# A change to a kernel

A Trainium2 kernel in raw Bass. Each change is traced through the code before it is run; then its result is given, and at the end why.

## The inputs

From the reference program:

~~~python
D_MODEL = 1024
BATCH = 1
SEQ = 256
DEPTH = 2
DEC_BATCH = 8
DEC_SEQ = 1
PAST_LEN = 1024
PAGE_SIZE = 128
N_POOL_LAYERS = (DEPTH + 1) // 2
N_NSA_LAYERS = DEPTH // 2
POOL_WINDOWS = (2, 4, 8, 16)
N_POOL_GROUPS = len(POOL_WINDOWS)
POOL_GROUP = D_MODEL // N_POOL_GROUPS
POOL_BUF = max(POOL_WINDOWS) - 1
N_HEADS = 16
HEAD_DIM = D_MODEL // N_HEADS
N_KV_HEADS = 4
GQA = N_HEADS // N_KV_HEADS
CMP_BLOCK = 32
SLC_BLOCK = 64
SLC_TOPK = 16
WINDOW = 512
Q_BLOCK = 64
N_BRANCH = 3
KV_W = N_KV_HEADS * HEAD_DIM
Q_W = N_HEADS * HEAD_DIM
NSA_IN_COLS = Q_W + 6 * KV_W + N_BRANCH * N_HEADS
FORCE_BONUS = 1000.0
D_FF = 3584
N_EXPERTS = 8
TOP_K = 2
EPS = 1e-6
NEG = -1e30
kernel_name = 'pool_nsa_hybrid_decode_step'
_drawn_inputs = setup_inputs
def setup_inputs(seed: int = 0) -> dict:
    key = jax.random.key(seed)
    k = jax.random.split(key, 24)
    f32 = jnp.float32
    n_pages = PAST_LEN // PAGE_SIZE
    n_used = DEC_BATCH * n_pages
    n_phys = n_used + n_used // 4
    win_buf = min(WINDOW, PAST_LEN)
    def nrm(kk, shape, s):
        return jax.random.normal(kk, shape, f32) * s
    page_table = jax.random.permutation(k[5], n_phys)[:n_used].astype(jnp.int32).reshape(DEC_BATCH, n_pages)
    return {
        'x_prompt': nrm(k[0], (BATCH, SEQ, D_MODEL), 1.0),
        'x_sample': nrm(k[1], (DEC_BATCH, DEC_SEQ, D_MODEL), 1.0),
        'state_pool': nrm(k[2], (N_POOL_LAYERS, DEC_BATCH, POOL_BUF, D_MODEL), 1.0),
        'cache_kv': nrm(k[3], (N_NSA_LAYERS, n_phys, PAGE_SIZE, 4, N_KV_HEADS, HEAD_DIM), 1.0),
        'state_win': nrm(k[4], (N_NSA_LAYERS, DEC_BATCH, win_buf, 2, N_KV_HEADS, HEAD_DIM), 1.0),
        'page_table': page_table,
        'norm_mix': 1.0 + nrm(k[6], (DEPTH, D_MODEL), 0.05),
        'w_pool': nrm(k[7], (N_POOL_LAYERS, N_POOL_GROUPS, POOL_GROUP, POOL_GROUP), POOL_GROUP ** -0.5),
        'pool_scale': 0.5 + nrm(k[8], (N_POOL_LAYERS, D_MODEL), 0.05),
        'w_nsa_in': nrm(k[9], (N_NSA_LAYERS, D_MODEL, NSA_IN_COLS), D_MODEL ** -0.5),
        'w_cmp_k': (1.0 + nrm(k[10], (N_NSA_LAYERS, CMP_BLOCK, N_KV_HEADS), 0.1)) / CMP_BLOCK,
        'w_cmp_v': (1.0 + nrm(k[11], (N_NSA_LAYERS, CMP_BLOCK, N_KV_HEADS), 0.1)) / CMP_BLOCK,
        'w_nsa_out': nrm(k[12], (N_NSA_LAYERS, Q_W, D_MODEL), Q_W ** -0.5),
        'norm_ffn': 1.0 + nrm(k[13], (DEPTH, D_MODEL), 0.05),
        'w_ffn_gate': nrm(k[14], (N_POOL_LAYERS, D_MODEL, D_FF), D_MODEL ** -0.5),
        'w_ffn_up': nrm(k[15], (N_POOL_LAYERS, D_MODEL, D_FF), D_MODEL ** -0.5),
        'w_ffn_down': nrm(k[16], (N_POOL_LAYERS, D_FF, D_MODEL), D_FF ** -0.5),
        'w_router': nrm(k[17], (N_NSA_LAYERS, D_MODEL, N_EXPERTS), D_MODEL ** -0.5),
        'w_moe_gate': nrm(k[18], (N_NSA_LAYERS, N_EXPERTS, D_MODEL, D_FF), D_MODEL ** -0.5),
        'w_moe_up': nrm(k[19], (N_NSA_LAYERS, N_EXPERTS, D_MODEL, D_FF), D_MODEL ** -0.5),
        'w_moe_down': nrm(k[20], (N_NSA_LAYERS, N_EXPERTS, D_FF, D_MODEL), D_FF ** -0.5),
        'norm_final': 1.0 + nrm(k[21], (D_MODEL,), 0.05),
    }
def setup_inputs(seed=0):
    import zlib
    import numpy as np
    out = dict(_drawn_inputs(seed))
    spreads = {}
    factors = {'w_cmp_k': 8.0, 'w_cmp_v': 6.163}
    for name, (base, spread) in spreads.items():
        noise = np.random.default_rng([zlib.crc32(name.encode()), seed]).standard_normal(out[name].shape)
        drawn = base * np.exp(spread * noise) if base else spread * noise
        out[name] = __import__('jax').numpy.asarray(drawn.astype(out[name].dtype))
    for name, factor in factors.items():
        out[name] = (out[name] * factor).astype(out[name].dtype)
    return out
~~~

## The kernel

This version passes the check below. Parts that the changes do not touch are left out, as marked.

~~~python
from contextlib import ExitStack
import numpy as np
import concourse.bass as bass
from concourse import mybir
F32 = mybir.dt.float32
I32 = mybir.dt.int32
ALU = mybir.AluOpType
ACT = mybir.ActivationFunctionType
AX = mybir.AxisListType.X
P = 128
D = 1024
NC = D // P
TP = 256
TS = 8
T = TP + TS
# ... lines 16 to 19 left out
NH, NKV, GQA, HD = 16, 4, 4, 64
KVW = NKV * HD
QW = NH * HD
PAST = 1024
PAGE = 128
NPAGE = PAST // PAGE
CMP = 32
NCMP_P = TP // CMP
NCMP_D = PAST // CMP
# ... lines 29 to 35 left out
FG = 512
NG = DFF // FG
FS = FG // P
NSLOT = 7
TILE = NC * FG
# ... lines 41 to 43 left out
EXPERT_TILES = 3 * NG
USES_BEFORE = 4
SLOPES = np.exp2(-8.0 * np.arange(1, NH + 1, dtype=np.float32) / NH).astype(np.float32)
def constants():
# ... lines 48 to 64 left out
    kp, g, k2 = np.arange(2)[:, None, None], np.arange(4)[None, :, None], np.arange(2)[None, None, :]
# ... lines 66 to 85 left out
def const_columns():
    at, cols = 0, {}
# ... lines 88 to 91 left out
class Steps:
    def __init__(self, eng, sem):
        self.eng, self.sem, self.n, self.per, self.it = eng, sem, 0, 0, None
    def __call__(self, ins):
        ins.then_inc(self.sem, 1)
        self.n += 1
    def settle(self):
        if self.it is None:
            self.eng.wait_ge(self.sem, self.n)
        else:
            self.eng.wait_ge(self.sem, self.it * self.per + self.n)
    def loop(self, it, per):
        self.it, self.per, self.start = it, per, self.n
# ... lines 105 to 111 left out
def build(nc, x_prompt, x_sample, state_pool, cache_kv, state_win, page_table, norm_mix, w_pool, pool_scale,
# ... lines 113 to 117 left out
    with ctx:
        def sb(name, shape, dt=F32):
            return ctx.enter_context(nc.sbuf_tensor(name, shape, dt))
        def sem(name):
            return ctx.enter_context(nc.semaphore(name))
        mm = nc.tensor.matmul
        tr = nc.tensor.transpose
        Q_SLOT0 = (EXPERT_TILES + 3) % NSLOT
        cols, n_const = const_columns()
        cst = sb("cst", [P, n_const])
        def K(name, rows=P):
            a, n = cols[name]
            return cst[0:rows, a:a + n]
        ident = K("ident")
        ones = K("ones")
        ring = sb("ring", [P, NSLOT, TILE])
        xT = sb("xT", [P, NC, T])
        hT = sb("hT", [P, NC, T])
# ... lines 136 to 140 left out
        rms = sb("rms", [P, T])
# ... lines 142 to 149 left out
        banks = ctx.enter_context(nc.psum_tensor("banks", [P, 8, 512], F32))
        def carve(base, *sizes):
            out, at = [], 0
            for n in sizes:
                out.append(base[:, at:at + n])
                at += n
            assert at <= base.shape[1], (at, base.shape)
            return out
        early = ring[:, 5:7, :].rearrange("p s n -> p (s n)")
        x_nat_f, xs_nat, st_nat, wpool_f, stT_f = carve(early, 2 * D, D, D, 2 * D, NC * TS * POOL_BUF)
# ... lines 160 to 162 left out
        sq_f, s2_f, s4_f, s8_f, s16_f, pl_f, pool_out, edge_f, ssum_f = carve(
            arena[:, :], NC * T, 8 * TP, 6 * TP, 4 * TP, 2 * TP, NC * T, D, 30, 16)
        sq = sq_f.rearrange("p (c t) -> p c t", c=NC)
        s2, s4, s8, s16 = (a.rearrange("p (c t) -> p c t", t=TP) for a in (s2_f, s4_f, s8_f, s16_f))
        pl = pl_f.rearrange("p (c t) -> p c t", c=NC)
        ssum = ssum_f.rearrange("p (c b) -> p c b", c=2)
        _, hid_f, sg_f = carve(arena[:, :], NC * T, 2 * FS * T, 2 * T)
# ... lines 170 to 178 stand in the diff
        zkv = zkv_f.rearrange("p (c t) -> p c t", c=12)
        KC_, VC_, KS_, VS_, KW_, VW_ = range(6)
        qT = qT_f.rearrange("p (a g t) -> p a g t", a=2, g=GQA)
        qz = qz_f.rearrange("p (a b m) -> p a b m", a=2, b=TS)
        qa = qa_f.rearrange("p (a m) -> p a m", a=2)
        kcz = kcz_f.rearrange("p (a k n) -> p a k n", a=2, k=2)
        kvn = kvn_f.rearrange("p (j n) -> p j n", j=2)
        gn = gn_f.rearrange("p (j n) -> p j n", j=3)
        pcp = pcp_f.rearrange("p (i h n) -> p i h n", i=2, h=NH)
        kcp = kcp_f.rearrange("p (a n) -> p a n", a=2)
        vcp = vcp_f.rearrange("p (a n) -> p a n", a=2)
        vcz = vcz_f.rearrange("p (m n) -> p m n", m=8)
        gd = gd_f.rearrange("p (r h) -> p r h", r=3)
        pn = pn_f.rearrange("p (r b) -> p r b", r=2)
# ... lines 193 to 205 stand in the diff
        PsT_f, PwT_f, PcT, PnT_f = carve(qz_f, 1024, 512, 128, 256)
        PsT = PsT_f.rearrange("p (c m) -> p c m", c=8)
        PwT = PwT_f.rearrange("p (c m) -> p c m", c=4)
        PnT = PnT_f.rearrange("p (r m) -> p r m", r=2)
        (_, xn_f, xe_f, mh_f, msg, ynat, Pm_f, Gm_f, GT, lg_f, l2_f, eq_f, oh1_f, oh2_f, sel_f, gate_f,
         posx_f, gx_f, one, ovr, items_f, yout_f) = carve(
            arena[:, :], NC * T, NTC * D, NC * CAP, 2 * FS * CAP, FS * CAP, D, T, T, T, 24, 24, 24, 24, 24,
# ... lines 213 to 219 left out
        posx, gx = (a.rearrange("p (j r e) -> p j r e", j=NTC, r=3) for a in (posx_f, gx_f))
        posc, gxc = (a.rearrange("p (j c) -> p j c", j=NTC) for a in (posx_f, gx_f))
        yout = yout_f.rearrange("p (j d) -> p j d", j=3)
        items = sb("items", [1, MAXI + 1], I32)
        n_items = sb("n_items", [1, 1], I32)
        eps = sb("eps", [P, 1])
        consts_in, vecs_in, xin, xsin, states_in, wpool_in, router_in, wgates_in, wcmp_in, pages_in = (
# ... lines 227 to 233 stand in the diff
                             "wb_ready"))
        sq_ready, ms_ready, rms_ready, h_ready = (sem(n) for n in ("sq_ready", "ms_ready", "rms_ready", "h_ready"))
        po_ps, po_sb, pooled, mixed, pool_added = (sem(n) for n in ("po_ps", "po_sb", "pooled", "mixed", "pool_added"))
        gu_ps, silu_done, hid_done, down_ps, ffn_added = (sem(n) for n in (
            "gu_ps", "silu_done", "hid_done", "down_ps", "ffn_added"))
        proj_ps, proj_act, proj_dve, nat_ps, nat_act, nat_dve, gates_ps, gate_e, gates_ready = (sem(n) for n in (
            "proj_ps", "proj_act", "proj_dve", "nat_ps", "nat_act", "nat_dve", "gates_ps", "gate_e", "gates_ready"))
        qz_zero, qz_ready, cp_ready, vcp_ps, vcp_sb, rep_ps, vcz_ready, cs_ps, cs_in, cs_exp, cs_w, pcT_ps, pcT_sb = (
            sem(n) for n in ("qz_zero", "qz_ready", "cp_ready", "vcp_ps", "vcp_sb", "rep_ps", "vcz_ready", "cs_ps",
                             "cs_in", "cs_exp", "cs_w", "pcT_ps", "pcT_sb"))
        kt_ps, kt_act, kt_dve, sc_done, comp_ps, kc_sb, kc_used = (sem(n) for n in (
            "kt_ps", "kt_act", "kt_dve", "sc_done", "comp_ps", "kc_sb", "kc_used"))
        dec_read, dec_max, dec_exp, imp_in, imp_ps, gd_ps, dprob = (sem(n) for n in (
            "dec_read", "dec_max", "dec_exp", "imp_in", "imp_ps", "gd_ps", "dprob"))
        ps_ps, ps_in, ps_max, ps_exp, pw_ready, pt_ps, pt_sb, pv_done, o_sb = (sem(n) for n in (
            "ps_ps", "ps_in", "ps_max", "ps_exp", "pw_ready", "pt_ps", "pt_sb", "pv_done", "o_sb"))
        vcn_ps, vcn_sb, pdt_ps, pdt_sb, od_ps, od_sb, wo_ps, wo_added = (sem(n) for n in (
            "vcn_ps", "vcn_sb", "pdt_ps", "pdt_sb", "od_ps", "od_sb", "wo_ps", "wo_added"))
        xn_ps, xn_act, xn_dve, lg_ps, top_gap, top_exp, sel_ready, pos_ps, table_ready = (sem(n) for n in (
            "xn_ps", "xn_act", "xn_dve", "lg_ps", "top_gap", "top_exp", "sel_ready", "pos_ps", "table_ready"))
        P_ready, G_ready, xe_ps, xe_sb, mgu_ps, msilu, mhid, mdn_ps = (sem(n) for n in (
            "P_ready", "G_ready", "xe_ps", "xe_sb", "mgu_ps", "msilu", "mhid", "mdn_ps"))
        gt_ps, gt_sb, yn_sb, so_ps, so_added, yt_ps, yt_act, yt_dve, y_stored = (sem(n) for n in (
            "gt_ps", "gt_sb", "yn_sb", "so_ps", "so_added", "yt_ps", "yt_act", "yt_dve",
            "y_stored"))
        od_nat, odt_ps = sem("od_nat"), sem("odt_ps")
        ident_in = sem("ident_in")
        dve_steps, eps_ready, wq_ready = sem("dve_steps"), sem("eps_ready"), sem("wq_ready")
# ... lines 262 to 267 left out
        def slot_view(s, shape):
            if shape == "up":
                return ring[:, s, :].rearrange("p (c f) -> p c f", c=NC)
            return ring[:, s, :].rearrange("p (q n) -> p q n", q=FS)
        def extra(s):
            return 16 if s in (O_TILE0 % NSLOT, (O_TILE0 + 1) % NSLOT) else 0
        def wait_tile(eng, t):
            eng.wait_ge(tile_in[t % NSLOT], 16 * (t // NSLOT + 1) + (16 if t >= O_TILE0 else 0))
        def wait_expert_tile(eng, i, j):
            s, u = j % NSLOT, j // NSLOT
            eng.wait_ge(tile_in[s], i * (16 * 3) + (16 * (USES_BEFORE + u + 1) + extra(s)))
        def ffn_tile(wg, wu, wd, j):
            g, kind = divmod(j, 3)
            if kind < 2:
# ... lines 282 to 289 stand in the diff
        @block.sync
        def _(sp):
            sp.dma_start(cst[:, 0:2 * P], consts[:, 0:2 * P]).then_inc(ident_in, 16)
            sp.dma_start(x_nat, x_prompt[0].rearrange("(j p) d -> p j d", p=P)).then_inc(xin, 16)
            sp.dma_start(xs_nat[0:TS, :], x_sample.rearrange("b q d -> (b q) d")).then_inc(xsin, 16)
            for n, v in enumerate((norm_mix[0], norm_mix[1], norm_ffn[0], norm_ffn[1], norm_final, pool_scale[0])):
# ... lines 296 to 300 left out
            for t in range(EXPERT_TILES + 5):
# ... lines 302 to 304 left out
                else:
                    g, kind = divmod(t - NSLOT, 3)
# ... lines 307 to 313 left out
                elif t < Q_TILE0:
                    c0 = QW + (t - KV_TILE0) * FG
                    src, shape = w_in_v[:, :, c0:c0 + FG], "up"
                else:
                    c0 = (t - Q_TILE0) * FG
# ... lines 319 to 324 left out
                if t == 8:
                    sp.dma_start(new_win_sample[0, :, 0:WIN - 1].rearrange("b w s k d -> b (w s k d)"),
                                 state_win[0, :, 1:WIN].rearrange("b w s k d -> b (w s k d)")).then_inc(rows_moved, 16)
            for n in range(2):
                t = O_TILE0 + n
                g, kind = divmod(t - NSLOT, 3)
                sp.wait_ge(down_ps if kind == 2 else gu_ps, (NC if kind == 2 else FS) * (g + 1))
                for k2 in range(2):
                    r0 = (2 * n + k2) * GQA * HD
                    sp.dma_start(slot_view(t % NSLOT, "down")[HD * k2:HD * (k2 + 1)],
                                 w_nsa_out[0, r0:r0 + GQA * HD].rearrange("(g d) n -> d g n", d=HD)
                                 ).then_inc(tile_in[t % NSLOT], 16)
            sp.wait_ge(proj_ps, 12)
            sp.wait_ge(pages_in, 16)
            def load_pages(b, half, dst, c0, c1, done):
                for n in range(4):
                    at = b * NPAGE + half * 4 + n
                    pid = sp.value_load(pages[0:1, at:at + 1], min_val=0, max_val=cache_kv.shape[1] - 1)
                    src = cache_kv[0, bass.ds(pid, 1)].rearrange("o t s k d -> (o t) (s k d)")
                    sp.dma_start(dst[:, n], src[:, c0:c1]).then_inc(done, 16)
            def expert_tile(i, j, weights):
                s = j % NSLOT
                if j >= NSLOT or not isinstance(i, int):
                    g, kind = divmod(j - NSLOT if j >= NSLOT else j + 2 * NSLOT, 3)
                    back = 0 if j >= NSLOT else NG
                    sp.wait_ge(mgu_ps if kind < 2 else mdn_ps, i * NG + (g + 1 - back))
                src, shape = ffn_tile(*weights, j)
                sp.dma_start(slot_view(s, shape), src).then_inc(tile_in[s], 16)
            first = [w[0, 0] for w in (w_moe_gate, w_moe_up, w_moe_down)]
            for b in range(TS):
                for half in range(2):
                    n = 2 * b + half
                    if n >= 3:
                        sp.wait_ge(comp_ps, n - 2)
                    load_pages(b, half, kbuf[n % 3].rearrange("p (n c) -> p n c", n=4), 0, 3 * KVW, kb_in[n % 3])
# ... lines 360 to 381 stand in the diff
            sp.wait_ge(wo_ps, NC)
            for j in range(5, EXPERT_TILES):
                expert_tile(0, j, first)
            def dyn(w, e):
                return w[0, bass.ds(e, 1)].rearrange("o a b -> (o a) b")
            with sp.Fori(1, NE) as i:
                for j in range(EXPERT_TILES):
                    expert_tile(i, j, [dyn(w, i) for w in (w_moe_gate, w_moe_up, w_moe_down)])
# ... lines 390 to 408 left out
        def _(gp):
# ... lines 410 to 422 left out
            gp.memset(qa_f, 0.0).then_inc(qz_zero, 1)
            gp.memset(kcz_f, 0.0).then_inc(qz_zero, 1)
            gp.wait_ge(nat_act, 5)
            gp.wait_ge(nat_dve, 4)
            for j in range(2):
                rows = slice(j * P, (j + 1) * P)
# ... lines 429 to 437 left out
        def _(pe):
# ... lines 439 to 451 left out
            for c in range(NC):
                for j in range(2):
                    tr(banks[:, c, j * P:(j + 1) * P], x_nat[:, j, c * P:(c + 1) * P], ident)
                tr(banks[:, c, TP:T], xs_nat[0:TS, c * P:(c + 1) * P], ident[0:TS, 0:TS]).then_inc(xt_ps, 1)
            pe.wait_ge(vecs_in, 6 * 16)
            pe.wait_ge(xt_dve, 3)
            tr(banks[:, 2, 0:48], vec_rows[:, :], ident[0:48, 0:48]).then_inc(vec_ps, 1)
# ... lines 459 to 533 left out
            for n in range(N_PROJ):
# ... lines 535 to 538 left out
                if n == N_PROJ - 1:
                    pe.wait_ge(wgates_in, 16)
                    w, rows = w_gates[:, :, :], 48
                else:
# ... lines 543 to 545 left out
                    w, rows = slot_view(t % NSLOT, "up"), P
                for c in range(NC):
# ... lines 548 to 553 left out
                    else:
                        at = c * FG + (n - 12) % GQA * P
# ... lines 556 to 564 left out
            for w in range(9):
                j, quad = divmod(w, 3)
                rows = P if j < 2 else TS
# ... lines 568 to 577 left out
            for j in range(3):
                rows = P if j < 2 else TS
# ... lines 580 to 592 left out
            def key_unit(n):
                b, u = divmod(n, 6)
                if u < 4:
                    hf, a = divmod(u, 2)
                    m = 2 * b + hf
                    if a == 0:
                        pe.wait_ge(kb_in[m % 3], 64 * (m // 3 + 1))
# ... lines 600 to 610 left out
            def prompt_compressed(quarter):
# ... lines 612 to 614 left out
                for g in range(2 * (quarter % 2), 2 * (quarter % 2) + 2):
                    for i in range(2):
                        at = ((a * GQA + g) * 2 + i) * 2 * NCMP_P
# ... lines 618 to 621 left out
            def unit_scores(n):
# ... lines 623 to 627 left out
                mm(banks[:, bank, :], qz[:, a, b], KT[:, n % 2], start=(b == 0 and a == 0),
                   stop=(b == TS - 1 and a == 1), skip_group_check=True).then_inc(sc_done, 1)
            def compress_half(m, s):
# ... lines 631 to 636 left out
                for pg in range(4):
                    for a in range(2):
                        at = ((s * NPAGE + 4 * hf + pg) * 2 + a) * 8
                        last = mm(banks[:, 6 + b % 2, at:at + 8], v[:, pg, s * KVW + P * a:s * KVW + P * (a + 1)],
                                  wb[:, s, 2 * a:2 * a + 2, :], start=True, stop=True)
                if s == 1:
                    last.then_inc(comp_ps, 1)
# ... lines 644 to 666 left out
            for i in range(2):
                last = tr(banks[:, 7, P * i:P * (i + 1)], pcp_f[:, P * i:P * (i + 1)], ident)
            last.then_inc(pcT_ps, 1)
            pe.wait_ge(gates_ready, 1)
            mm(banks[:, 6, 64:112], K("spread_b", TS), gn[0:TS, 2, :], start=True, stop=True).then_inc(gd_ps, 1)
            pe.wait_ge(dec_read, 1)
            for b in range(TS):
                for a in range(2):
                    n = 2 * b + a
                    last = tr(banks[0:NCMP_D, n // 4, (n % 4) * P:(n % 4 + 1) * P], vcT[:, b, a], ident)
                if b % 2:
# ... lines 678 to 749 stand in the diff
                    for c in range(8):
                        last = tr(banks[:, c // 4, (c % 4) * P:(c % 4 + 1) * P], sc_s[:, c * P:(c + 1) * P], ident)
                        if c % 4 == 3:
                            last.then_inc(pdt_ps, 1)
                    for c in range(4):
                        last = tr(banks[:, 2, c * P:(c + 1) * P], sc_w[:, c * P:(c + 1) * P], ident)
                    last.then_inc(pdt_ps, 1)
                    tr(banks[0:NCMP_D, 3, 0:P], sc_c, ident)
                    for r in range(2):
# ... lines 759 to 772 stand in the diff
            pe.wait_ge(o_sb, 8)
            for c in range(NC):
                if c >= 4:
                    pe.wait_ge(wo_added, c - 3)
                for m in range(8):
                    a, g = divmod(m, GQA)
                    last = mm(banks[:, 4 + c % 4, 0:T],
                              slot_view((O_TILE0 + a) % NSLOT, "down")[:, g, c * P:(c + 1) * P], hT[:, m],
# ... lines 781 to 821 left out
            def expert_step(i, g):
# ... lines 823 to 830 left out
                for kind in range(2):
                    wait_expert_tile(pe, i, 3 * g + kind)
# ... lines 833 to 876 left out
            for w in (0, 2, 4, 1, 3, 5):
                j, hf = divmod(w, 2)
                rows = P if j < 2 else TS
# ... lines 880 to 885 left out
        def _(act):
            fn = nc.scalar.activation
            def norm(k, added=None, base=0):
                for c in range(NC):
# ... lines 890 to 893 left out
                    fn(sq[:, c], xT[:, c], ACT.Square).then_inc(sq_ready, 1)
                act.wait_ge(ms_ready, k + 1)
                fn(rms[:, :], banks[:, 0, 0:T], ACT.Sqrt, bias=eps[:, 0:1], scale=1.0 / D).then_inc(rms_ready, 1)
            for c in range(1, NC, 2):
                act.wait_ge(xt_ps, c + 1)
                nc.scalar.copy(xT[:, c], banks[:, c, 0:T]).then_inc(xt_act, 1)
            act.wait_ge(eps_ready, 1)
            norm(0)
            for hf in range(2):
                act.wait_ge(st_ps, hf + 1)
                nc.scalar.copy(stT_f[:, 480 * hf:480 * (hf + 1)], banks[:, 1 + 2 * hf, 0:480]).then_inc(st_sb, 1)
# ... lines 905 to 909 left out
            for u in range(FS * NG):
# ... lines 911 to 913 left out
                fn(sg[:, u % 2], banks[:, u % 2, 0:T], ACT.Silu).then_inc(silu_done, 1)
            norm(2, ffn_added, NC * (NG - 1))
            for n in range(0, N_PROJ, 2):
                act.wait_ge(proj_ps, n + 1)
                if n < 12:
                    nc.scalar.copy(zkv[:, n], banks[:, n % 4, 0:T]).then_inc(proj_act, 1)
                elif n < 20:
                    nc.scalar.mul(qT[:, (n - 12) // GQA, (n - 12) % GQA], banks[:, n % 4, 0:T], SCALE).then_inc(proj_act, 1)
                else:
                    nc.scalar.copy(gz[0:48, :], banks[0:48, n % 4, 0:T]).then_inc(proj_act, 1)
            for w in range(0, 9, 2):
# ... lines 925 to 927 left out
                nc.scalar.copy(dst, banks[0:(P if j < 2 else TS), 4 + w % 4, :]).then_inc(nat_act, 1)
            act.wait_ge(gates_ps, 1)
            fn(gn[:, 0:2], banks[:, 5, 0:96].rearrange("p (j n) -> p j n", j=2), ACT.Exp, scale=-1.0)
            fn(gn[0:TS, 2], banks[0:TS, 5, 96:144], ACT.Exp, scale=-1.0).then_inc(gate_e, 1)
            for n in range(0, UNITS, 2):
# ... lines 933 to 935 left out
                nc.scalar.copy(KT[:, n % 2], banks[:, 4 + n % 2, :]).then_inc(kt_act, 1)
                if n == 18:
                    act.wait_ge(cs_in, 1)
                    fn(pcp_f, pcp_f, ACT.Exp).then_inc(cs_exp, 1)
            act.wait_ge(pcT_ps, 1)
            nc.scalar.copy(pcT, banks[:, 7, 0:TP]).then_inc(pcT_sb, 1)
            act.wait_ge(dec_max, 1)
            fn(sc_c, sc_c, ACT.Exp, bias=sm[:, 0:1], accum_out=sm[:, 3:4]).then_inc(dec_exp, 1)
            for q in range(4):
                act.wait_ge(vcn_ps, q + 1)
                nc.scalar.copy(vcn[0:NCMP_D, 2 * q:2 * q + 2].rearrange("p b n -> p (b n)"),
                               banks[0:NCMP_D, q, :]).then_inc(vcn_sb, 1)
            act.wait_ge(dec_max, 2)
            fn(sc_s, sc_s, ACT.Exp, bias=sm[:, 1:2], accum_out=sm[:, 4:5])
            fn(sc_w, sc_w, ACT.Exp, bias=sm[:, 2:3], accum_out=sm[:, 5:6]).then_inc(dec_exp, 1)
            for q, dst in enumerate((PsT_f[:, 0:512], PsT_f[:, 512:1024], PwT_f)):
                act.wait_ge(pdt_ps, q + 1)
                nc.scalar.copy(dst, banks[:, q, :]).then_inc(pdt_sb, 1)
# ... lines 954 to 980 stand in the diff
                nc.scalar.copy(xn[0:CAP, w // 2, 0:512], banks[0:CAP, w, :]).then_inc(xn_act, 1)
            act.wait_ge(top_gap, 1)
            fn(one[0:CAP, 6:9], one[0:CAP, 6:9], ACT.Exp).then_inc(top_exp, 1)
            def xe_copies():
                for hf in range(2):
                    nc.scalar.copy(xe[:, 4 * hf:4 * hf + 4].rearrange("p c s -> p (c s)"),
# ... lines 987 to 991 left out
            with act.Fori(0, count) as i:
                for g in range(NG):
# ... lines 994 to 996 left out
                    fn(msg, banks[:, g % 2, 0:FS * CAP], ACT.Silu).then_inc(msilu, 1)
                act.wait_ge(mdn_ps, i * NG + NG)
                for hf in range(2):
                    nc.scalar.copy(ynat[0:CAP, 512 * hf:512 * (hf + 1)], banks[0:CAP, 4 + hf, :]).then_inc(yn_sb, 1)
# ... lines 1001 to 1003 left out
            for w in range(0, 6, 2):
                act.wait_ge(yt_ps, w // 2 + 1)
                rows = P if w < 4 else TS
                nc.scalar.copy(yout[0:rows, w // 2, 0:512], banks[0:rows, w, :]).then_inc(yt_act, 1)
        @block.vector
        def _(dve):
            V = nc.vector
            tt, ts, stt, red = V.tensor_tensor, V.tensor_scalar, V.scalar_tensor_tensor, V.tensor_reduce
            step = Steps(dve, dve_steps)
            def norm(k, v):
# ... lines 1014 to 1016 left out
                for c in range(NC):
                    stt(hT[:, c], xT[:, c], vecT[:, v, c:c + 1], rstd[:, :], ALU.mult, ALU.mult).then_inc(h_ready, 1)
            V.memset(eps[:, :], EPS).then_inc(eps_ready, 1)
            for c in range(0, NC, 2):
                dve.wait_ge(xt_ps, c + 1)
                V.tensor_copy(xT[:, c], banks[:, c, 0:T]).then_inc(xt_dve, 1)
            dve.wait_ge(vec_ps, 1)
            V.tensor_copy(vecT[:, :, :].rearrange("p v c -> p (v c)"), banks[:, 2, 0:48]).then_inc(vec_sb, 1)
# ... lines 1025 to 1037 left out
            for g, (s, w) in enumerate(zip((s2, s4[:, 0:2], s8[:, 0:2], s16), POOL_WINDOWS)):
# ... lines 1039 to 1048 left out
                stt(pl[:, cs, TP:T], ssum, 1.0 / w, hT[:, cs, TP:T], ALU.mult, ALU.subtract).then_inc(pooled, 1)
# ... lines 1050 to 1064 left out
            for g in range(NG + 1):
                if g == 1:
                    dve.wait_ge(wkT_ps, 1)
                    V.tensor_copy(wkT[:, :, :, :].rearrange("p a s c -> p (a s c)"), banks[:, 4, 0:128]).then_inc(wkT_sb, 1)
# ... lines 1069 to 1090 left out
            def compress_prompt():
                dve.wait_ge(proj_act, 2)
                dve.wait_ge(proj_dve, 2)
                for s, kind in enumerate((KC_, VC_)):
                    for a in range(2):
                        at = (2 * s + a) * TP
# ... lines 1097 to 1102 left out
                for k2 in range(2):
                    half = slice(HD * k2, HD * (k2 + 1))
# ... lines 1105 to 1107 left out
            for n in range(1, N_PROJ, 2):
# ... lines 1109 to 1113 left out
                if n < 12:
                    V.tensor_copy(zkv[:, n], banks[:, n % 4, 0:T]).then_inc(proj_dve, 1)
# ... lines 1116 to 1119 left out
            V.tensor_copy(vcn_p[0:NCMP_P, :], banks[0:NCMP_P, 7, 0:KVW]).then_inc(vcp_sb, 1)
            for w in range(1, 9, 2):
# ... lines 1122 to 1124 left out
                V.tensor_copy(dst, banks[0:(P if j < 2 else TS), 4 + w % 4, :]).then_inc(nat_dve, 1)
# ... lines 1126 to 1128 left out
            for a in range(2):
                for k2 in range(2):
                    at = qz0 + a * TS * P + (2 * a + k2) * GQA
# ... lines 1132 to 1142 left out
            V.reciprocal(gn[0:TS, 2], gn[0:TS, 2]).then_inc(gates_ready, 1)
            pc3 = pcp_f.rearrange("p (x n) -> p x n", n=NCMP_P)
            def compressed_softmax():
# ... lines 1146 to 1155 left out
                tt(pc3, pc3, bc(spread[:, 0:32], 2, NCMP_P), ALU.subtract).then_inc(cs_in, 1)
# ... lines 1157 to 1163 left out
            def compressed_weights():
# ... lines 1165 to 1177 left out
                tt(pc3, pc3, bc(spread[:, 0:32], 2, NCMP_P), ALU.mult).then_inc(cs_w, 1)
            for n in range(1, UNITS, 2):
# ... lines 1180 to 1182 left out
                V.tensor_copy(KT[:, n % 2], banks[:, 4 + n % 2, :]).then_inc(kt_dve, 1)
# ... lines 1184 to 1187 left out
                if n % 6 == 5:
                    b = n // 6
                    dve.wait_ge(comp_ps, 2 * b + 2)
                    if b >= 2:
                        dve.wait_ge(kc_used, b - 1)
                    for s in range(2):
                        at = s * 128
                        v = banks[:, 6 + b % 2, at:at + 128].rearrange("p (n a k q) -> p a n k q", n=NPAGE, a=2, k=2)
                        dst = (kcT[:, b % 2] if s == 0 else vcT[:, b]).rearrange("p a (n q) -> p a n q", n=NPAGE)
                        for k2 in range(2):
                            half = slice(HD * k2, HD * (k2 + 1))
                            last = V.tensor_copy(dst[half], v[half, :, :, k2, :])
                    last.then_inc(kc_sb, 1)
                if n == 17:
                    compressed_softmax()
# ... lines 1203 to 1209 stand in the diff
                width = P * (i + 1)
                dve.wait_ge(ps_ps, n + 1)
                if n >= 4:
                    dve.wait_ge(pt_ps, n - 3)
                stt(PR[:, n % 4, :, 0:width], bc(K("dist_p")[:, TP - width:TP], 1, 2), float(SLOPES[hd]),
                    banks[:, 4 + n % 2, :].rearrange("p (r t) -> p r t", r=2)[:, :, 0:width], ALU.mult, ALU.add
                    ).then_inc(ps_in, 1)
                dve.wait_ge(ps_in, n + 1)
                red(pst[:, n % 4, NEG_MAX], PR[:, n % 4, :, 0:width], AX, ALU.max, negate=True).then_inc(ps_max, 1)
# ... lines 1219 to 1232 left out
            stt(sc_c, K("dist_c"), slope, banks[:, 3, 32:32 + NCMP_D], ALU.mult, ALU.add).then_inc(dec_read, 1)
# ... lines 1234 to 1246 left out
            red(sm16[:, 0:NSLC_D], sc_c.rearrange("p (j r) -> p j r", r=SLC // CMP), AX, ALU.add).then_inc(imp_in, 1)
# ... lines 1248 to 1262 left out
            red(sm[:, 2:3], sc_w, AX, ALU.max, negate=True).then_inc(dec_max, 1)
# ... lines 1264 to 1275 left out
            ts(pn[:, 1, :], K("is_b"), sc_w[:, WIN:WIN + 1], None, ALU.mult).then_inc(dprob, 1)
            def prompt_weights(n):
                hd, i = head(n)
                width = P * (i + 1)
                o = n % 4
                dve.wait_ge(ps_exp, n + 1)
                step(V.reciprocal(pst[:, o, INV_SUM], pst[:, o, SUM]))
                step.settle()
                step(tt(pst[:, o, WEIGHT], pst[:, o, INV_SUM],
                        gn[:, i, NH:3 * NH].rearrange("p (r h) -> p r h", r=2)[:, :, hd], ALU.mult))
# ... lines 1286 to 1309 stand in the diff
            dve.wait_ge(wo_added, NC)
            norm(3, V_FFN1)
            R = slice(0, CAP)
            top = one[R]
            dve.wait_ge(stored, 16 * 9)
            dve.wait_ge(lg_ps, 1)
            step(V.tensor_copy(lg[R], banks[R, 6, 0:NTC * NE].rearrange("p (j e) -> p j e", j=NTC)))
            step.settle()
            order3 = bc(K("e_order", CAP), 1, NTC)
            for r, (src, oh) in enumerate(((lg, oh1), (l2, oh2))):
# ... lines 1320 to 1336 left out
            V.tensor_copy(sel[R], sel[R]).then_inc(sel_ready, 1)
            for w in range(1, 6, 2):
                dve.wait_ge(xn_ps, w + 1)
                V.tensor_copy(xn[0:CAP, w // 2, 512:1024], banks[0:CAP, w, :]).then_inc(xn_dve, 1)
# ... lines 1341 to 1371 left out
            V.tensor_copy(items[0:1, :], items_f[0:1, 0:MAXI + 1]).then_inc(so_added, NC)
            dve.wait_ge(so_added, NC)
            V.tensor_copy(n_items[0:1, :], ovr[0:1, 49:50]).then_inc(table_ready, 1)
# ... lines 1375 to 1407 left out
            for w in range(1, 6, 2):
                dve.wait_ge(yt_ps, 3 + w // 2 + 1)
                rows = P if w < 4 else TS
# ... lines 1411 to 1433 left out
~~~

## The check

Each version is built for the chip and then run in the instruction-level simulator with its race detector on. The run must end, and the outputs must be finite and agree with the reference within bounds. A version can fail by a data race, a semaphore race, a deadlock, NaN or inf, wrong values, a read of memory that it has not written, or a refusal by the build. The simulator fills memory that was never written with NaN and refuses most reads of bytes that still belong to an earlier tile. The race detector takes semaphore waits and drains, with what follows from them, as order. Queue order serves between TensorE's matmuls and transposes, except in the row-tile case below; on another engine it does not order a compute instruction's write after an earlier compute instruction's read, whatever the distance. It also counts as data races, when nothing orders them, two engines on one PSUM bank and 32-partition quadrant, reads included; two matmuls from different row tiles of one tiling mode into one bank and quadrant; and two Pool instructions in which different Q7 cores both read or both write the same 16 partitions, the cores being counted from each operand's start partition. A wait on an engine's compute instruction covers its earlier compute instructions. Most reads of SBUF or PSUM bytes last written under another tensor's name are refused, padding included.

## Change 1, to the kernel above

~~~diff
--- before.py
+++ after.py
@@ -170,9 +170,9 @@
         hid = hid_f.rearrange("p (s f t) -> p s f t", s=2, f=FS)
         sg = sg_f.rearrange("p (s t) -> p s t", s=2)
         (zkv_f, qT_f, qz_f, kvn_f, kvs, sc_s, sc_w, sc_c, gn_f, pcp_f, kcp_f, vcp_f, vcz_f, pcT, sm,
-         sm16, gd_f, gdec, pn_f, spread, qa_f, kcz_f) = carve(
+         sm16, gd_f, gdec, pn_f, spread, qa_f, kcz_f, pst_f) = carve(
             arena[:, :], 12 * T, 8 * T, 2048, 3072, 1536, PAST + 1, WIN + 1, NCMP_D, 3 * 48, 256, 16, 16,
-            1024, 256, 16, 64, 48, 3, 2 * TS, 64, 2 * P, 4 * NCMP_P)
+            1024, 256, 16, 64, 48, 3, 2 * TS, 64, 2 * P, 4 * NCMP_P, 4 * 8)
         wq = [arena[:, 20 * T + 2048:20 * T + 2048 + TILE], ring[:, Q_SLOT0, :]]
         gz = rms
         vcn_p = sc_w[:, 0:KVW]
@@ -193,13 +193,16 @@
         late = ring[:, 0:3, :].rearrange("p s n -> p (s n)")
         kb0, kb1, kb2, kt_f, kw_f, vcT_f, kcT_f = carve(late, 3072, 3072, 3072, 1024, 1024, 512, 128)
         kbuf = [kb0, kb1, kb2]
+        vbuf = [kb1, kb2, kb0, ring[:, Q_SLOT0, 0:3072]]
+        V_SLOT = (1, 2, 0, 3)
         KT = kt_f.rearrange("p (s t) -> p s t", s=2)
         KWn = kw_f.rearrange("p (c n) -> p c n", c=4)
         vcT = vcT_f.rearrange("p (b a n) -> p b a n", b=TS, a=2)
         kcT = kcT_f.rearrange("p (s a n) -> p s a n", s=2, a=2)
-        PR_f, PT_f, pst_f, odn = carve(ring[:, (Q_SLOT0 + 1) % NSLOT, :], 4 * 512, 3 * 512, 4 * 8, KVW)
+        PR_f, PT_f = carve(ring[:, (Q_SLOT0 + 1) % NSLOT, :], 4 * 512, 4 * 512)
+        odn = rms[:, 0:KVW]
         PR = PR_f.rearrange("p (s r t) -> p s r t", s=4, r=2)
-        PT = PT_f.rearrange("p (s t) -> p s t", s=3)
+        PT = PT_f.rearrange("p (s t) -> p s t", s=4)
         pst = pst_f.rearrange("p (s n r) -> p s n r", s=4, n=4)
         NEG_MAX, SUM, INV_SUM, WEIGHT = range(4)
         vcn = late[:, 9216:9216 + 2048].rearrange("p (b n) -> p b n", b=TS)
@@ -227,7 +230,7 @@
             sem(n) for n in ("consts_in", "vecs_in", "xin", "xsin", "states_in", "wpool_in", "router_in", "wgates_in",
                              "wcmp_in", "pages_in"))
         tile_in = [sem(f"tile_in{s}") for s in range(NSLOT)]
-        kb_in = [sem(f"kb_in{i}") for i in range(3)]
+        kb_in = [sem(f"kb_in{i}") for i in range(4)]
         stored, rows_moved, kw_in = sem("stored"), sem("rows_moved"), sem("kw_in")
         xt_ps, xt_act, xt_dve, st_ps, st_sb, vec_ps, vec_sb, wkT_ps, wkT_sb, wb_ready = (
             sem(n) for n in ("xt_ps", "xt_act", "xt_dve", "st_ps", "st_sb", "vec_ps", "vec_sb", "wkT_ps", "wkT_sb",
@@ -282,8 +285,9 @@
                 w = (wg, wu)[kind]
                 return w.rearrange("(c p) f -> p c f", p=P)[:, :, g * FG:(g + 1) * FG], "up"
             return wd.rearrange("(q p) n -> p q n", p=P)[:, g * FS:(g + 1) * FS, :], "down"
-        def kb_value(n):
-            return sum(16 * (4 if m < 2 * TS else 9) for m in range(n % 3, n + 1, 3))
+        K_LOADS = (6, 5, 5, 0)
+        def vb_value(b):
+            return 16 * (4 * K_LOADS[V_SLOT[b % 4]] + 9 * (b // 4 + 1))
         GCOL = QW + 6 * KVW
         w_in_v = w_nsa_in[0].rearrange("(c p) n -> p c n", p=P)
         block = ctx.enter_context(nc.Block())
@@ -360,22 +364,21 @@
                 if b:
                     sp.wait_ge(kt_ps, 6 * b)
                 sp.dma_start(KWn, state_win[0, b, :, 0].rearrange("(c p) k d -> p c (k d)", p=P)).then_inc(kw_in, 16)
-                if b == 2:
+            for b in range(TS):
+                if b < 3:
+                    sp.wait_ge(comp_ps, 2 * TS - 2 + b)
+                elif b == 3:
                     sp.wait_ge(proj_ps, N_PROJ - 1)
-                    expert_tile(0, 3, first)
-            for b in range(TS):
-                n = 2 * TS + b
-                if b < 3:
-                    sp.wait_ge(comp_ps, n - 2)
                 else:
-                    sp.wait_ge(od_ps, b - 2)
+                    sp.wait_ge(od_ps, b - 3)
+                buf, done = vbuf[b % 4], kb_in[V_SLOT[b % 4]]
                 for half in range(2):
-                    load_pages(b, half, kbuf[n % 3][:, half * 1024:(half + 1) * 1024].rearrange("p (n c) -> p n c", n=4),
-                               3 * KVW, 4 * KVW, kb_in[n % 3])
-                sp.dma_start(kbuf[n % 3][:, 2048:3072].rearrange("p (c n) -> p c n", c=4),
-                             state_win[0, b, :, 1].rearrange("(c p) k d -> p c (k d)", p=P)).then_inc(kb_in[n % 3], 16)
+                    load_pages(b, half, buf[:, half * 1024:(half + 1) * 1024].rearrange("p (n c) -> p n c", n=4),
+                               3 * KVW, 4 * KVW, done)
+                sp.dma_start(buf[:, 2048:3072].rearrange("p (c n) -> p c n", c=4),
+                             state_win[0, b, :, 1].rearrange("(c p) k d -> p c (k d)", p=P)).then_inc(done, 16)
             sp.wait_ge(od_ps, TS)
-            for j in range(3):
+            for j in range(4):
                 expert_tile(0, j, first)
             sp.wait_ge(odt_ps, TS)
             expert_tile(0, 4, first)
@@ -678,72 +681,85 @@
                     last.then_inc(vcn_ps, 1)
             pe.wait_ge(imp_in, 1)
             mm(banks[:, 6, 0:NSLC_D], K("same_kv"), sm16[:, 0:NSLC_D], start=True, stop=True).then_inc(imp_ps, 1)
-            def where(n):
-                m, r = divmod(n, 4)
+            def where(pair):
+                m, i = divmod(pair, 2)
                 a, g = divmod(m, GQA)
-                k2, i = divmod(r, 2)
-                return m, a, g, k2, i, slice(HD * k2, HD * (k2 + 1))
-            def prompt_scores(n):
-                m, a, g, k2, i, half = where(n)
-                if n >= 2:
-                    pe.wait_ge(ps_in, n - 1)
+                return m, a, g, i
+            def prompt_scores(pair):
+                m, a, g, i = where(pair)
                 for r, kind in enumerate((KS_, KW_)):
-                    last = mm(banks[:, 4 + n % 2, 256 * r:256 * r + P * (i + 1)], qT[half, a, g, i * P:(i + 1) * P],
-                              zkv[half, 2 * kind + a, 0:P * (i + 1)], start=True, stop=True)
-                last.then_inc(ps_ps, 1)
-            def prompt_transposes(n):
-                i = n % 2
-                pe.wait_ge(pw_ready, n + 1)
-                if n >= 2:
-                    pe.wait_ge(pt_sb, n - 1)
-                for r in range(2):
-                    for t in range(i + 1):
-                        at = (r * (i + 1) + t) * P
-                        last = tr(banks[:, 2 + n % 2, at:at + P], PR[:, n % 4, r, t * P:(t + 1) * P], ident)
-                last.then_inc(pt_ps, 1)
-            def prompt_values(n):
-                m, a, g, k2, i, half = where(n)
-                if n % 4 == 0:
+                    for k2 in range(2):
+                        if pair and r == 0:
+                            pe.wait_ge(ps_in, 2 * pair - 1 + k2)
+                        half = slice(HD * k2, HD * (k2 + 1))
+                        last = mm(banks[:, 4 + k2, 256 * r:256 * r + P * (i + 1)], qT[half, a, g, i * P:(i + 1) * P],
+                                  zkv[half, 2 * kind + a, 0:P * (i + 1)], start=True, stop=True)
+                        if r == 1:
+                            last.then_inc(ps_ps, 1)
+            def prompt_transposes(pair):
+                m, a, g, i = where(pair)
+                for k2 in range(2):
+                    n = 2 * pair + k2
+                    pe.wait_ge(pw_ready, n + 1)
+                    if pair:
+                        pe.wait_ge(pt_sb, n - 1)
+                    for r in range(2):
+                        for t in range(i + 1):
+                            at = (r * (i + 1) + t) * P
+                            last = tr(banks[:, 2 + k2, at:at + P], PR[:, n % 4, r, t * P:(t + 1) * P], ident)
+                    last.then_inc(pt_ps, 1)
+            def prompt_values(pair):
+                m, a, g, i = where(pair)
+                if i == 0:
                     if m >= 2:
                         pe.wait_ge(o_sb, m - 1)
                     mm(banks[:, m % 2, 0:TP], vcz[:, m], pcT, start=True, stop=False, skip_group_check=True)
-                pe.wait_ge(pt_sb, n + 1)
+                pe.wait_ge(pt_sb, 2 * pair + 2)
                 for r, kind in enumerate((VS_, VW_)):
                     for t in range(i + 1):
-                        at = (r * (i + 1) + t) * P
-                        c0 = kind * KVW + (2 * a + k2) * HD
-                        last = mm(banks[half, m % 2, i * P:(i + 1) * P], kvn[:, t, c0:c0 + HD],
-                                  PT[:, n % 3, at:at + P], start=False, stop=(r == 1 and t == i),
-                                  skip_group_check=True)
-                last.then_inc(pv_done, 1)
-            def decode_values(b, quarter):
-                n = 2 * TS + b
-                if quarter == 0:
-                    pe.wait_ge(kb_in[n % 3], kb_value(n))
-                    if b >= 2:
-                        pe.wait_ge(od_sb, b - 1)
-                hs = slice(NH * b, NH * (b + 1))
-                out = banks[0:NH, 6 + b % 2, 0:KVW]
+                        for k2 in range(2):
+                            half = slice(HD * k2, HD * (k2 + 1))
+                            at = (r * (i + 1) + t) * P
+                            c0 = kind * KVW + (2 * a + k2) * HD
+                            last = mm(banks[half, m % 2, i * P:(i + 1) * P], kvn[:, t, c0:c0 + HD],
+                                      PT[:, (2 * pair + k2) % 4, at:at + P], start=False, stop=(r == 1 and t == i),
+                                      skip_group_check=True)
+                            if r == 1 and t == i:
+                                last.then_inc(pv_done, 1)
+            def decode_values(pair, quarter):
+                both = (2 * pair, 2 * pair + 1)
+                for b in both:
+                    if quarter == 0:
+                        pe.wait_ge(kb_in[V_SLOT[b % 4]], vb_value(b))
+                        if pair >= 2:
+                            pe.wait_ge(od_sb, 2 * pair - 2)
+                outs = [banks[32 * (b % 2):32 * (b % 2) + NH, 6 + pair % 2, 0:KVW] for b in both]
+                hs = [slice(NH * b, NH * (b + 1)) for b in both]
                 if quarter == 0:
                     for r, kind in enumerate((VS_, VW_)):
-                        mm(out, PnT[0:TS, r, hs], kvs[0:TS, kind * KVW:(kind + 1) * KVW], start=(r == 0), stop=False)
-                    mm(out, PcT[0:NCMP_D, hs], vcn[0:NCMP_D, b, :], start=False, stop=False)
+                        for x in range(2):
+                            mm(outs[x], PnT[0:TS, r, hs[x]], kvs[0:TS, kind * KVW:(kind + 1) * KVW], start=(r == 0), stop=False)
+                    for x, b in enumerate(both):
+                        mm(outs[x], PcT[0:NCMP_D, hs[x]], vcn[0:NCMP_D, b, :], start=False, stop=False)
                 for c in range(3 * quarter, 3 * quarter + 3):
-                    prob = PsT[:, c, hs] if c < 8 else PwT[:, c - 8, hs]
-                    last = mm(out, prob, kbuf[n % 3][:, c * KVW:(c + 1) * KVW], start=False, stop=(c == 11))
-                if quarter == 3:
-                    last.then_inc(od_ps, 1)
-            def decode_outputs(b):
-                pe.wait_ge(od_nat, b + 1)
-                for a in range(2):
-                    last = tr(banks[:, 6 + b % 2, KVW + NH * a:KVW + NH * (a + 1)], odn[0:NH, P * a:P * (a + 1)],
-                              ident[0:NH, 0:NH])
-                last.then_inc(odt_ps, 1)
+                    for x, b in enumerate(both):
+                        prob = PsT[:, c, hs[x]] if c < 8 else PwT[:, c - 8, hs[x]]
+                        last = mm(outs[x], prob, vbuf[b % 4][:, c * KVW:(c + 1) * KVW], start=False, stop=(c == 11))
+                        if c == 11:
+                            last.then_inc(od_ps, 1)
+            def decode_outputs(pair):
+                for b in (2 * pair, 2 * pair + 1):
+                    rows = slice(32 * (b % 2), 32 * (b % 2) + NH)
+                    pe.wait_ge(od_nat, 2 * pair + 2)
+                    for a in range(2):
+                        at = KVW + 32 * (b % 2) + NH * a
+                        last = tr(banks[:, 6 + pair % 2, at:at + NH], odn[rows, P * a:P * (a + 1)], ident[rows, rows])
+                    last.then_inc(odt_ps, 1)
             pe.wait_ge(pcT_sb, 1)
-            for n in range(36):
-                if n < 32:
-                    prompt_scores(n)
-                if n == 1:
+            for p in range(18):
+                if p < 16:
+                    prompt_scores(p)
+                if p == 0:
                     keep_clock(7, 7)
                     pe.wait_ge(vcn_sb, 4)
                     pe.wait_ge(dprob, 1)
@@ -759,14 +775,13 @@
                         last = tr(banks[0:TS, 3, P * (r + 1):P * (r + 2)], pn[:, r, :], ident)
                     last.then_inc(pdt_ps, 1)
                     pe.wait_ge(pdt_sb, 5)
-                if 2 <= n < 34:
-                    prompt_transposes(n - 2)
-                if 3 <= n < 35:
-                    prompt_values(n - 3)
-                if 2 <= n < 34:
-                    decode_values((n - 2) // 4, (n - 2) % 4)
-                if n >= 7 and n % 4 == 3:
-                    decode_outputs(n // 4 - 1)
+                if 1 <= p < 17:
+                    decode_values((p - 1) // 4, (p - 1) % 4)
+                    prompt_transposes(p - 1)
+                if p >= 2:
+                    prompt_values(p - 2)
+                if p >= 5 and p % 4 == 1:
+                    decode_outputs(p // 4 - 1)
             for c in range(2):
                 wait_tile(pe, O_TILE0 + c)
             pe.wait_ge(od_sb, TS)
@@ -954,27 +969,29 @@
             act.wait_ge(pdt_ps, 4)
             nc.scalar.copy(PcT[0:NCMP_D, :], banks[0:NCMP_D, 3, 0:P]).then_inc(pdt_sb, 1)
             nc.scalar.copy(PnT_f[0:TS, :], banks[0:TS, 3, P:3 * P]).then_inc(pdt_sb, 1)
-            for n in range(35):
-                if n < 32:
-                    act.wait_ge(ps_max, n + 1)
-                    width = P * (n % 2 + 1)
-                    for r in range(2):
-                        last = fn(PR[:, n % 4, r, 0:width], PR[:, n % 4, r, 0:width], ACT.Exp,
-                                  bias=pst[:, n % 4, NEG_MAX, r:r + 1], accum_out=pst[:, n % 4, SUM, r:r + 1])
-                    last.then_inc(ps_exp, 1)
-                if 2 <= n < 34:
-                    q = n - 2
-                    width = 2 * P * (q % 2 + 1)
-                    act.wait_ge(pt_ps, q + 1)
-                    if q >= 3:
-                        act.wait_ge(pv_done, q - 2)
-                    nc.scalar.copy(PT[:, q % 3, 0:width], banks[:, 2 + q % 2, 0:width]).then_inc(pt_sb, 1)
-                if n >= 6 and n % 4 == 2:
-                    b = n // 4 - 1
-                    act.wait_ge(od_ps, b + 1)
-                    if b:
-                        act.wait_ge(odt_ps, b)
-                    nc.scalar.copy(odn[0:NH, :], banks[0:NH, 6 + b % 2, 0:KVW]).then_inc(od_nat, 1)
+            for p in range(18):
+                if p < 16:
+                    width = P * (p % 2 + 1)
+                    for n in (2 * p, 2 * p + 1):
+                        act.wait_ge(ps_max, n + 1)
+                        for r in range(2):
+                            last = fn(PR[:, n % 4, r, 0:width], PR[:, n % 4, r, 0:width], ACT.Exp,
+                                      bias=pst[:, n % 4, NEG_MAX, r:r + 1], accum_out=pst[:, n % 4, SUM, r:r + 1])
+                        last.then_inc(ps_exp, 1)
+                if 1 <= p < 17:
+                    width = 2 * P * ((p - 1) % 2 + 1)
+                    for q in (2 * p - 2, 2 * p - 1):
+                        act.wait_ge(pt_ps, q + 1)
+                        if q >= 4:
+                            act.wait_ge(pv_done, q - 3)
+                        nc.scalar.copy(PT[:, q % 4, 0:width], banks[:, 2 + q % 2, 0:width]).then_inc(pt_sb, 1)
+                if p >= 4 and p % 4 == 0:
+                    for b in (p // 2 - 2, p // 2 - 1):
+                        rows = slice(32 * (b % 2), 32 * (b % 2) + NH)
+                        act.wait_ge(od_ps, b + 1)
+                        if b >= 2:
+                            act.wait_ge(odt_ps, b - 1)
+                        nc.scalar.copy(odn[rows, :], banks[rows, 6 + (b // 2) % 2, 0:KVW]).then_inc(od_nat, 1)
             norm(3, wo_added)
             for w in range(0, 6, 2):
                 act.wait_ge(xn_ps, w + 1)
@@ -1203,7 +1220,7 @@
             def head(n):
                 m, r = divmod(n, 4)
                 a, g = divmod(m, GQA)
-                k2, i = divmod(r, 2)
+                i, k2 = divmod(r, 2)
                 return (2 * a + k2) * GQA + g, i
             def prompt_max(n):
                 hd, i = head(n)
@@ -1286,24 +1303,27 @@
                 step.settle()
                 tt(PR[:, o, :, 0:width], PR[:, o, :, 0:width], bc(pst[:, o, WEIGHT], 2, width), ALU.mult
                    ).then_inc(pw_ready, 1)
-            for n in range(37):
-                if 2 <= n < 32:
-                    prompt_max(n)
-                if 1 <= n < 33:
-                    prompt_weights(n - 1)
-                if n >= 7 and (n - 7) % 4 == 0:
-                    m = (n - 7) // 4
+            for p in range(18):
+                if 1 <= p < 16:
+                    prompt_max(2 * p)
+                    prompt_max(2 * p + 1)
+                if p < 16:
+                    prompt_weights(2 * p)
+                    prompt_weights(2 * p + 1)
+                if p >= 3 and p % 2 == 1:
+                    m = (p - 3) // 2
                     dve.wait_ge(pv_done, 4 * m + 4)
                     V.tensor_copy(hT[:, m, 0:TP], banks[:, m % 2, 0:TP]).then_inc(o_sb, 1)
-                if n >= 8 and n % 4 == 0:
-                    b = n // 4 - 2
-                    dve.wait_ge(odt_ps, b + 1)
-                    for k2 in range(2):
-                        half = slice(HD * k2, HD * (k2 + 1))
-                        v = banks[half, 6 + b % 2, KVW:KVW + 48].rearrange("p (a x) -> p a x", a=2)
-                        last = V.tensor_copy(hT[half, :, TP + b].rearrange("p (a g) -> p a g", a=2),
-                                             v[:, :, GQA * k2:GQA * (k2 + 1)])
-                    last.then_inc(od_sb, 1)
+                if p >= 5 and p % 4 == 1:
+                    for b in (p // 2 - 2, p // 2 - 1):
+                        dve.wait_ge(odt_ps, 2 * (b // 2) + 2)
+                        for k2 in range(2):
+                            half = slice(HD * k2, HD * (k2 + 1))
+                            at = KVW + 32 * (b % 2)
+                            v = banks[half, 6 + (b // 2) % 2, at:at + 48].rearrange("p (a x) -> p a x", a=2)
+                            last = V.tensor_copy(hT[half, :, TP + b].rearrange("p (a g) -> p a g", a=2),
+                                                 v[:, :, GQA * k2:GQA * (k2 + 1)])
+                        last.then_inc(od_sb, 1)
             for c in range(NC):
                 dve.wait_ge(wo_ps, c + 1)
                 tt(xT[:, c], banks[:, 4 + c % 4, 0:T], xT[:, c], ALU.add).then_inc(wo_added, 1)
~~~

### Trace

1. The hunks, in order.
- `pst_f` (32 words) moves to the end of the `arena` carve.
- New `vbuf` (kb1, kb2, kb0, ring slot `Q_SLOT0`) and `V_SLOT`. `PT` gets 4 slots. `odn` becomes `rms[:, 0:KVW]`.
- `kb_in` gets a fourth semaphore.
- `vb_value` with `K_LOADS` replaces `kb_value`.
- Sync: value loads rotate over four buffers. Expert tile 3 moves behind `od_ps >= TS`.
- TensorE: the helpers work on pairs. Scores go to banks 4+k2, transposes to 2+k2, decode outputs to partitions 0 and 32 of bank 6+pair%2.
- The TensorE loop runs p = 0..17.
- ScalarE loop: `PT` slot q%4, `odn` rows 0:16 and 32:48.
- `head` swaps `i` and `k2`.
- VectorE loop: pairs, with `od_sb` copies waiting on `odt_ps`.

2. Space. `PR` + `PT` = 2048 + 2048 = 4096 words = `TILE` (8 × 512), an exact fit. The arena carve now ends at word 15717 + 32 = 15749. The size of `arena` is in lines left out. `pst` lies beyond `wq[0]` (words 7328 to 11424), and `red(pst[..., NEG_MAX])` writes it before ScalarE reads it under `ps_max`.

3. Do the `kb_in` counts match? Key loads n = 0..15 use slot n%3: slot 0 takes 0,3,…,15 (6 loads), slots 1 and 2 take 5 each, which agrees with `(6, 5, 5, 0)`. Each value load is 8 pages + 1 window = 9 DMAs. b=0: 16·(20+9) = 464 on `kb_in[1]`. b=3: 144 on `kb_in[3]`. b=6: slot 0, 16·(24+18) = 672. The next load on a slot waits for `od_ps`, so no later increment can fill a count early.

4. Is a value buffer overwritten while in use? kb1 last held keys n=13, and b=0 waits `comp_ps >= 14`. kb2 (n=14) waits 15, kb0 (n=15) waits 16. For b=4, `od_ps >= 1` is the c=11 matmul of b=0. For b=7, `od_ps >= 4` is that of b=3. Those increments come in b order. For b=3 the buffer is ring slot `Q_SLOT0`, the second `wq` tile, guarded by `proj_ps >= N_PROJ - 1`, the count after the last q projection (the final projection reads `w_gates`). Expert tiles 0..3 follow `od_ps >= 8`. Tile 4 follows `odt_ps >= 8`, which comes from `decode_outputs(3)` at p=17, issued after `prompt_values(15)`, the last reader of `PT`. All closed.

5. `prompt_scores`. The operands `qT[half]` start at partition 0 (k2=0) or 64 (k2=1), two row tiles. They write banks 4 and 5 respectively, so no bank sees both. Pair 1 waits `ps_in` 1 then 2, the VectorE reads of n=0 and n=1; pair 15 waits 29 and 30. `ps_ps` rises once per k2 at r=1, matching `wait_ge(ps_ps, n + 1)` and bank `4 + n % 2`. With n = 4m + 2i + k2 = 2·pair + k2, the new `head` gives the same i and k2. The calls for n=0 and n=1 are in lines left out.

6. `PR`, `PT` and banks 0 to 3. Transposes of n wait `pw_ready >= n+1` and `pt_sb >= n-1`; `pdt_sb >= 5` at p=0 covers the earlier decode copies, so n=2 waiting for 1 looks too low. ScalarE's `pt_sb` counts only the `PT` copies, and count 1 is the copy of q=0 out of bank 2, so it is right. The copy q=4 into slot 0 waits `pv_done >= 1`, the last k2=0 matmul of pair 0. `prompt_values` waits `pt_sb >= 2*pair+2`. `pv_done` reaches 4m+4 after pair 2m+1, and the reuse of bank m%2 waits `o_sb >= m-1`.

7. `decode_values`. `outs` are partitions 0:16 and 32:48 of one bank, each with its own `start=True`. The Trainium skill, "PSUM — Partial Sum Buffer", says groups in different quadrants of a bank are independent, so both sums survive. All operands start at partition 0, a single row tile. ScalarE reads rows 0:16 after `od_ps >= 1` while TensorE may still write rows 32:48, which is another quadrant. Pair 2 reuses bank 6 after `od_sb >= 2`, pair 3 bank 7 after 4; both VectorE reads are done by then.

8. `odn` in `rms`. `gz` shares those bytes. ScalarE has waited `gates_ps >= 1` earlier; the instructions reading `gz` are left out. The write for b=2 waits `odt_ps >= 1` (rows 0:16 read), b=3 waits 2, b=7 waits 6. Each row block is written before `od_nat >= 2*pair+2` lets TensorE read it.

9. `decode_outputs(0)` at p=5, by hand.
- `wait_ge(od_nat, 2)`.
- b=0: `tr(banks[:, 6, 256:272], odn[0:16, 0:128], ident[0:16, 0:16])`, then columns 272:288, which increments `odt_ps`.
- b=1: `wait_ge(od_nat, 2)` again, already met.
- `tr(banks[:, 6, 288:304], odn[32:48, 0:128], ident[32:48, 32:48])`, then 304:320.

The Trainium skill, "TensorE: Matmul & The Clock Gate", states that a transpose is a matmul and that the row tile follows the operands' start partition. So b=0 runs in row tile 0 and b=1 in row tile 32, with identical shapes (16 rows, 128 output partitions), hence one tiling mode. Both write bank 6 on all four quadrants. Does anything order them? The only wait between is on `od_nat`, raised by ScalarE before either transpose began. TensorE never waits on `odt_ps`, and no drain stands there. Queue order does not serve across row tiles of one tiling mode that write the same bank and quadrant. The Trainium skill, "PSUM — Partial Sum Buffer", says different row tiles cannot access one bank at once, and software must synchronise them; different addresses in the same bank and quadrant still collide. The suspicion holds: a PSUM bank conflict, repeated at p=9, 13 and 17.

10. The VectorE gather. The 48-column view has stride 24 in `a`, so it reads column at + 24a + 4·k2 + g = at + 16a + (2a+k2)·4 + g, at most at+31, inside the written block. Both b wait `odt_ps >= 2*(b//2)+2`, after all four transposes. Indices: p=5 gives b=0,1; p=17 gives 6,7.

11. Is there a cycle before p=5 ends? TensorE p=4 needs `ps_in` 7,8 and `pw_ready` 7,8 (VectorE p=3), `pt_sb` up to 6 (ScalarE p=3). ScalarE p=4 needs `ps_max` 10 (VectorE p=4), `pv_done` 4 (TensorE p=3), and `pt_ps` 8 and `od_ps` 2 (TensorE p=4). TensorE p=5 needs the loads b=2,3, `pw_ready` 10, `pt_sb` 8 and `od_nat` 2, all from earlier trips. VectorE p=5 needs `pv_done` 8 and `odt_ps` 2 from TensorE p=5, which needs nothing from VectorE p=5. The loads b=4,5 need `od_ps` 1,2 and are consumed at p=9. Every wait can be met.

12. Weighing. Counts, buffer reuse, indices and progress close on printed lines. The arena size is the one unseen quantity, with a growth of only 128 bytes per partition. The fault of step 9 is present on every schedule: adjacent transposes from row tiles 0 and 32 into the same bank and quadrants with no order between them. The forecast is that the kernel builds, runs to p=5, and is stopped by a data race on bank 6 in `decode_outputs(0)`.

Verdict before the run: it fails with a data race (chance of passing: 10 in 100).

### Result

The version failed with a data race.

~~~text
PsumBankConflict: PSUM bank conflict (core 0): PE WRITE(banks) and the earlier PE WRITE(banks) both use PSUM bank 6, partitions 0-31, and nothing orders them: the earlier instruction is PE instruction #1671 and engine PE is only synchronized with PE instructions through #1636. PSUM collision: two Tensor Engine matmuls from different row tiles (stationary operands at SBUF partitions 0 and 32, tiling mode 32x128) write the same PSUM bank quadrant (partitions 0-127 and 0-127) without ordering. The PE array runs different row tiles of one tiling mode concurrently; on trn2 this is NRT error 1004 (PSUM_COLLISION) at 4 or more fp32 columns per matmul and silently wrong sums at 1-2 columns.
Prior Instruction I-4500 :  PE Matmult out=[dt.float32@banks_set+3344:[[4096, 128], [1, 16]]] in=[dt.float32@cst_set:[[2805, 16], [1, 16]], dt.float32@rms_set+128:[[264, 16], [1, 128]]] start_tensor_calc=True stop_tensor_calc=True is_transpose=True tile_size=(32, 128) tile_position=(0, 0)  update:S[odt_ps]++1
Current Instruction I-4502 :  PE Matmult wait:S[od_nat]>=2 out=[dt.float32@banks_set+3360:[[4096, 128], [1, 16]]] in=[dt.float32@cst_set+89792:[[2805, 16], [1, 16]], dt.float32@rms_set+8448:[[264, 16], [1, 128]]] start_tensor_calc=True stop_tensor_calc=True is_transpose=True tile_size=(32, 128) tile_position=(32, 0) 
~~~

## Trying a fix

Step 9 found it: I-4500 is the `odn[0:16]` transpose that raises `odt_ps`, and I-4502 the first `odn[32:48]` one, whose `od_nat` wait orders nothing between them. TensorE has to wait for the even item's `odt_ps` count before the odd transposes, in all four pairs.

~~~diff
--- before.py
+++ after.py
@@ -752,4 +752,6 @@
                     rows = slice(32 * (b % 2), 32 * (b % 2) + NH)
                     pe.wait_ge(od_nat, 2 * pair + 2)
+                    if b % 2:
+                        pe.wait_ge(odt_ps, b)
                     for a in range(2):
                         at = KVW + 32 * (b % 2) + NH * a
~~~

For odd b, `odt_ps >= b` is reached by the preceding even item's second transpose, already issued, so no cycle arises, and the wait covers both its transposes. Later increments follow the wait. The next use of the same bank waits for `od_sb`, so pairs stay ordered. The remaining risk is a later fault in left-out lines or in the `rms` and arena reuse after p=5. Chance of passing: 88 in 100.

The patched version passed the check.

The run confirms that waiting for `odt_ps >= b` before the odd item's transposes, in every pair, satisfies the check; the patched version was not run on a chip. The patch cures the fault with the order that was missing. It gives up the overlap between the even and odd transposes of a pair and keeps the rest of the change, `odn` in `rms` included. The later fault in left-out lines that the forecast allowed for did not appear.

## Why change 1 failed

The deciding rule is in the Trainium skill, "PSUM — Partial Sum Buffer": different row tiles may not write one bank and quadrant at once, even at disjoint columns. Before the change every such transpose read `odn[0:NH, ...]`, one row tile, so queue order served. A chip would be harmed too when the two overlap: at 16 columns each, page and message give error 1004 (not run).

The trace in hindsight. Step 9 decided it. Steps 2 (size of `arena`), 5 (the calls for n=0 and n=1) and 8 (the readers of `gz`) rested on left-out lines, so step 12 was wrong to call the arena size the one unseen quantity. The failing run settles the arena doubt, since the kernel built. The patched version keeps `odn` in `rms` and every wait of steps 3 to 8, 10 and 11 unchanged, and its pass supports them in the simulator only. The trace named no second fault, and the run of the patched version showed none.

To carry over. When a change moves a matmul's or transpose's SBUF operands to a new start partition such as 32, list the TensorE instructions that write the same PSUM bank and quadrant from another row tile of the same tiling mode. Queue order does not separate them, nor do disjoint columns; a wait on the earlier one's completion semaphore does.
